# A change to a kernel

A Trainium2 kernel in raw Bass. Each change is traced through the code before it is run; then its result is given, and at the end why.

## The inputs

From the reference program:

~~~python
D_MODEL = 1024
BATCH = 1
SEQ = 256
DEPTH = 1
N_META = 16
GDN_HEADS = 8
GDN_DK = 128
GDN_DV = 128
CONV_WIDTH = 4
CHUNK = 64
ATT_HEADS = 8
ATT_KV_HEADS = 2
ATT_HD = 128
ATT_GROUP = ATT_HEADS // ATT_KV_HEADS
IDX_HEADS = 8
IDX_HD = 64
TOPK_MAX = 256
Q_BLOCK = 128
ROPE_THETA = 10000.0
D_FF = 4 * D_MODEL
EPS = 1e-6
GDN_QK_W = GDN_HEADS * GDN_DK
GDN_V_W = GDN_HEADS * GDN_DV
ATT_Q_W = ATT_HEADS * ATT_HD
ATT_KV_W = ATT_KV_HEADS * ATT_HD
SPLITS = (GDN_QK_W, GDN_QK_W, GDN_V_W, GDN_V_W, GDN_HEADS, GDN_HEADS,
          ATT_Q_W, ATT_KV_W, ATT_KV_W, IDX_HEADS * IDX_HD, IDX_HD, IDX_HEADS,
          D_MODEL, D_MODEL)
N_IN = sum(SPLITS)
GRID_W = 64
CTX_LEN = 256
N_HEADS = 8
HEAD_DIM = D_MODEL // 16
QK_W = N_HEADS * 2 * HEAD_DIM
V_W = N_HEADS * 2 * HEAD_DIM
ATTN_SCALE = HEAD_DIM ** -0.5
ROT_FREQS = HEAD_DIM // 4
ROPE_BASE = 10000.0
LAMBDA_STD = 0.1
F_GROUPS = 4
F_GROUP_DIM = D_MODEL // 8
F_W = F_GROUPS * F_GROUP_DIM
Q_OFF = 0
K_OFF = Q_OFF + QK_W
def setup_inputs(seed=0):
    out = dict(first_inputs(seed))
    for name, value in second_inputs(seed + 1).items():
        if name != "x":
            out[name + "_2"] = value
    return out
def setup_inputs(seed=0):
    import zlib
    import numpy as np
    out = dict(_drawn_inputs(seed))
    spreads = {}
    factors = {'gdn_norm': 3.819,
     'post_mix_norm': 3.606,
     'pre_mlp_norm': 4.044,
     'post_mlp_norm': 4.626,
     'ctx_2': 3.254,
     'b_mod_2': 4.923,
     'norm1_g_2': 8.0,
     'norm2_g_2': 8.0,
     'lam_q1_2': 64.0,
     'lam_k1_2': 8.0,
     'lam_q2_2': 8.0,
     'lam_k2_2': 7.838,
     'subln_g_2': 44.262,
     'b_router_group_2': 8.0,
     'b_router_expert_2': 25.706,
     'final_g_2': 23.389}
    for name, (base, spread) in spreads.items():
        noise = np.random.default_rng([zlib.crc32(name.encode()), seed]).standard_normal(out[name].shape)
        drawn = base * np.exp(spread * noise) if base else spread * noise
        out[name] = __import__('jax').numpy.asarray(drawn.astype(out[name].dtype))
    for name, factor in factors.items():
        out[name] = (out[name] * factor).astype(out[name].dtype)
    return out
~~~

## The kernel

This version passes the check below. Parts that the changes do not touch are left out, as marked.

~~~python
import math
from contextlib import ExitStack
import concourse.bass as bass
import numpy as np
from concourse import mybir
D = 1024
KT = D // 128
META = 16
SEQ = 256
T = META + SEQ
H = 8
CH = 128
# ... lines 13 to 18 left out
CTX = 256
DFF = 4096
FT = DFF // 128
EPS = 1e-6
N_EXP = 16
# ... lines 24 to 26 left out
PAIRS = N_EXP // 2
CAP = 64
UNIT_COLS = 256
SLOTS = 6
# ... lines 31 to 33 left out
MOD_TILES = 6 * D // 128
# ... lines 35 to 38 left out
    at, out = 0, {}
# ... lines 40 to 49 left out
SM, SM_W = _layout([("g_pre_mix", KT), ("g_post_mix", KT), ("g_pre_mlp", KT), ("g_post_mlp", KT),
# ... lines 51 to 55 left out
def weight_order():
    order = [("gk", u) for u in range(4)] + [("gv", u) for u in range(4)] + [("gq", u) for u in range(4)]
# ... lines 58 to 77 left out
    for pair in range(PAIRS):
# ... lines 79 to 87 stand in the diff
MORE = 11
EXPERT_SLOTS = SLOTS + MORE
MAX_EXTRA = PAIRS * (SEQ // CAP - 1)
# ... lines 91 to 94 left out
        self.eng, self.sem, self.n = eng, sem, 0
# ... lines 96 to 98 left out
    def settle(self):
        self.eng.wait_ge(self.sem, self.n)
class Banks:
    def __init__(self, full, free):
        self.full, self.free = full, free
        self.turn, self.filled, self.freed = 0, [0] * 8, [0] * 8
        self.at, self.full_when, self.free_when = {}, {}, {}
    def take(self, name, drains, bank=None):
        if bank is None:
            bank = self.turn % 8
            self.turn += 1
        before = self.freed[bank]
        self.freed[bank] += drains
        self.at[name] = bank
        self.free_when[name] = self.freed[bank]
        return bank, before
    def fill(self, name):
        bank = self.at[name]
# ... lines 117 to 119 left out
def build(nc, stream, h_in, ctx_in, c1_in, c2_in, sm_in, ws_in, wr_in, lam_in, out):
    f32 = mybir.dt.float32
    ALU, ACT, AX = mybir.AluOpType, mybir.ActivationFunctionType, mybir.AxisListType.X
    mul, add, sub = ALU.mult, ALU.add, ALU.subtract
    top = ExitStack()
    with top:
        def sb(stack, name, *shape):
            return stack.enter_context(nc.sbuf_tensor(name, list(shape), f32))
        def sbr(stack, name, *shape):
            return stack.enter_context(nc.sbuf_tensor(name, list(shape), mybir.dt.float32r))
        def sem(name):
            return top.enter_context(nc.semaphore(name))
        with ExitStack() as same:
            ring_low = sbr(same, "ring_low", 128, SLOTS, KT * UNIT_COLS)
        ring = sb(top, "ring", 128, SLOTS, KT * UNIT_COLS)
        c1 = sb(top, "c1", 128, C1_W)
        sm = sb(top, "sm", 128, SM_W)
        hT = sb(top, "hT", 128, KT, SEQ)
        modT = sb(top, "modT", 128, MOD_TILES, 2)
        silu_c = sb(top, "silu_c", 128, KT, QUAD)
        mod_rows = sb(top, "mod_rows", 128, MOD_SLOTS, UNIT_COLS)
        a1 = sb(top, "a1", 128, KT, 2)
        a2 = sb(top, "a2", 128, KT)
# ... lines 143 to 148 stand in the diff
            return c1[0:rows, a:a + w]
        def small(name):
            a, w = SM[name]
            return sm[:, a:a + w]
        ident, upper = cst("ident"), cst("upper")
        ones, eps = sb(top, "ones", 128, 128)[:, :], sb(top, "eps", 128, 1)[:, :]
# ... lines 155 to 163 left out
            nT = sb(mixer, "nT", 128, KT, T)
# ... lines 165 to 175 left out
                vc = sb(m, "vc", 128, H, T)
                qc = sb(m, "qc", 128, H, T)
# ... lines 178 to 215 left out
        with ExitStack() as m:
            ctxT = sb(m, "ctxT", 128, KT, CTX)
            with ExitStack() as early:
                _first = sb(early, "before_nM", 128, (FT - KT // 2) * 2 * SEQ)
                nM = sb(early, "nM", 128, KT, SEQ)
            up = sbr(m, "up", 128, FT, 2, SEQ)
            with ExitStack() as outer:
                mix = sb(outer, "mix", 128, KT, SEQ)
                sq = sb(outer, "sq", 128, KT, SEQ)
            nMs = sbr(m, "nMs", 128, KT, 2, SEQ)
            hidden_now = sb(m, "hidden_now", 128, 2, 512)
        with ExitStack() as m:
            q2 = sb(m, "q2", 128, H, SEQ)
            with ExitStack() as same:
                with ExitStack() as also:
                    merged2_low = sbr(also, "merged2_low", 128, KT, SEQ)
# ... lines 232 to 234 left out
                sq_heads = sb(same, "sq_heads", 128, KT, SEQ)
# ... lines 236 to 242 left out
                sq1 = sb(same, "sq1", 128, KT, SEQ)
# ... lines 244 to 254 left out
                hcl_plain = sb(same, "hcl_plain", 128, 4, KT, SEQ)
# ... lines 256 to 258 left out
            h2 = sb(m, "h2", 128, KT, SEQ)
# ... lines 260 to 276 left out
            more = sb(m, "more", 128, MORE, KT * UNIT_COLS)
# ... lines 278 to 281 left out
        psum = [top.enter_context(nc.psum_tensor(f"bank{b}", [128, 512], f32)) for b in range(8)]
        banks = Banks([sem(f"bank_full{b}") for b in range(8)], [sem(f"bank_free{b}") for b in range(8)])
        unit_loaded = [sem(f"unit_loaded{s}") for s in range(SLOTS)]
# ... lines 285 to 291 stand in the diff
        block = top.enter_context(nc.Block())
        def ring_unit(g):
            return g % SLOTS, g // SLOTS + 1
# ... lines 295 to 302 stand in the diff
        def expert_place(n, i):
# ... lines 304 to 318 left out
        def full(eng, name):
            eng.wait_ge(*banks.full_when[name])
            return psum[banks.at[name]]
        def free(name):
            return banks.free[banks.at[name]]
        def emptied(eng, name, but=0):
            eng.wait_ge(banks.free[banks.at[name]], banks.free_when[name] - but)
        ones_ready = sem("ones_ready")
        sq_ready = sem("sq_ready")
        silu_ready = sem("silu_ready")
        sig_ready = sem("sig_ready")
        nT_ready = sem("nT_ready")
# ... lines 331 to 343 left out
        nmax_ready = sem("nmax_ready")
# ... lines 345 to 351 stand in the diff
        hcl_ready = sem("hcl_ready")
        roped2_ready = sem("roped2_ready")
        heads_ready = sem("heads_ready")
        merged2_ready = sem("merged2_ready")
        h2_ready = sem("h2_ready")
# ... lines 357 to 370 left out
        norm_ready = sem("norm_ready")
        norm_high_ready = sem("norm_high_ready")
# ... lines 373 to 385 left out
        scattered = sem("scattered")
        out_ready = sem("out_ready")
# ... lines 388 to 418 left out
        @block.tensor
# ... lines 420 to 427 stand in the diff
            def by_k(s, cols=UNIT_COLS):
                return ring[:, s, :].rearrange("p (k n) -> p k n", n=cols)
            def take(name, drains=1, bank=None):
                b, before = banks.take(name, drains, bank)
                if before:
                    pe.wait_ge(banks.free[b], before)
                return psum[b]
            def done(name, ins):
                ins.then_inc(banks.fill(name), 1)
            def group(dst, pairs):
# ... lines 438 to 456 stand in the diff
                s, cnt = unit(kind, u)
                d = SPLIT[(kind, u)]
                pe.wait_ge(high_ready, d + 1)
# ... lines 460 to 468 stand in the diff
                    for j in range(2):
                        w = high_w[:, k, j * 128:(j + 1) * 128]
# ... lines 471 to 476 stand in the diff
                        last = nc.tensor.matmul(into[j], low_w[:, k, j * 128:(j + 1) * 128], high_x(k), start=False, stop=(k == KT - 1), skip_group_check=True)
                    if j == 0 and len(names) == 2:
                        done(names[0], last)
                last.then_inc(unit_used[s], 1)
                banks.full_when[names[-1]] = (unit_used[s], cnt)
# ... lines 482 to 489 left out
            def mod_columns(a, b):
                emptied(pe, ("mod_row", b - 1))
                dst = take(("mod", a))
                for t in range(2 * (b - a)):
# ... lines 494 to 515 stand in the diff
            pe.wait_ge(ws_loaded, 16)
# ... lines 517 to 601 left out
            for n in range(len(LEVEL_ITEMS)):
                level_p(n)
# ... lines 604 to 610 stand in the diff
            done("meta_v", nc.tensor.matmul(dst[:, 0:128], metas[:, 9, :], metas[:, 7, :], start=True, stop=True))
# ... lines 612 to 654 left out
# ... lines 655 to 661 stand in the diff
# ... lines 662 to 718 left out
            for u in range(4):
                split_tiles("gate_b", u, tokens(nT_high), tokens(nT_low), SEQ, [("gate_b", u)])
                split_tiles("bd", u, whole(y_dsa_high), whole(y_dsa_low), SEQ, [("bd", u)],
# ... lines 722 to 734 stand in the diff
                split_tiles("up", u, lambda k: nMs[:, k, 0, :], lambda k: nMs[:, k, 1, :], SEQ, [("up", u)],
# ... lines 736 to 741 stand in the diff
                    s, cnt, d, (high_w, low_w) = split_unit("down", cp * 4 + kg)
                    if cp == 0:
                        pe.wait_ge(up_ready, 4 * kg + 4)
                    for k in range(KT):
                        for j in range(2):
# ... lines 747 to 752 stand in the diff
                            last = nc.tensor.matmul(dst[:, j * SEQ:(j + 1) * SEQ], low_w[:, k, j * 128:(j + 1) * 128], up[:, kg * KT + k, 0, :],
                                                    start=False, stop=(kg == 3 and k == KT - 1), skip_group_check=True)
# ... lines 755 to 771 stand in the diff
                return lambda k: hcl[:, part, k, :]
# ... lines 773 to 775 left out
                split_tiles("q2", u, lat(0), lat(1), SEQ, [("q2", u)], lambda k: pe.wait_ge(hcl_ready, k + 1) if u == 0 else None)
# ... lines 777 to 842 left out
            for n in range(len(ATT) + 3):
# ... lines 844 to 849 left out
                if 1 <= n <= len(ATT):
# ... lines 851 to 857 stand in the diff
            for half in range(2):
# ... lines 859 to 890 left out
# ... lines 891 to 906 stand in the diff
# ... lines 907 to 934 left out
            def gather(count):
                pe.wait_ge(pick_ready, count * 8 + 4)
                for ft in range(KT):
# ... lines 938 to 950 stand in the diff
                    half_rows(n, again, 2 * q, psum[q // 2][:, (q % 2) * 256:(q % 2 + 1) * 256], xs, KT, UNIT_COLS)
                if not first:
                    scatter(count - 1)
                pe.wait_ge(hid_rows_ready, count + 1)
# ... lines 955 to 970 left out
# ... lines 971 to 988 stand in the diff
                    sp.dma_start(ring[:, s, :], stream[i * SLOTS + s]).then_inc(unit_loaded[s], 16)
            s_last, n_last = ring_unit(ORDER.index(("wo2", 3)))
            sp.wait_ge(unit_used[s_last], n_last)
# ... lines 992 to 998 left out
            with sp.Fori(0, extra) as x:
                pair = sp.value_load(plan[0:1, bass.ds(x, 1)], min_val=0, max_val=PAIRS - 1)
                for i in range(EXPERT_UNITS):
# ... lines 1002 to 1013 stand in the diff
            emptied(pool, ("GB", H - 1))
            for n, (l, g) in enumerate(LEVEL_ITEMS):
                if n >= 2:
                    pool.wait_ge(*banks.full_when[("P", n - 2)])
# ... lines 1018 to 1028 left out
        def _(act):
            step = Steps(act, act_step)
            A = nc.scalar.activation
            def evac(name, dst, width, scale=1.0):
                src = full(act, name)[0:dst.shape[0], 0:width]
                if len(dst.shape) == 3:
                    src = src.rearrange("p (a b) -> p a b", b=dst.shape[2])
                A(dst, src, ACT.Copy, scale=scale).then_inc(free(name), 1)
# ... lines 1037 to 1041 left out
            def highs(end):
                for d in range(highs_done[0], end):
                    s, n = split_place(d)
                    act.wait_ge(unit_loaded[s], 16 * n)
                    if d >= 2:
                        split_used(act, d - 2)
                    A(w_high[:, d % 2, :], ring[:, s, :], ACT.Copy).then_inc(high_ready, 1)
                    highs_done[0] = d + 1
            def after_unit(kind, u):
# ... lines 1051 to 1062 stand in the diff
                src = kc[:, i, :] if i < 8 else qc[:, 2 * (i - 8):2 * (i - 8) + 2, META:T]
# ... lines 1064 to 1199 left out
            for u in range(4):
                after_unit("gate_b", u)
                if u >= 2:
# ... lines 1203 to 1224 stand in the diff
            act.wait_ge(ctx_loaded, 16)
            for u in range(16):
# ... lines 1227 to 1229 left out
                A(hidden_now[:, u % 2, :], full(act, ("up", u))[:, :], ACT.Relu).then_inc(free(("up", u)), 1)
                emptied(act, ("up", u))
# ... lines 1232 to 1260 stand in the diff
            for k in range(KT):
                act.wait_ge(norm_ready, KT + k + 1)
                A(hcl[:, 0, k, :], hcl_plain[:, 1, k, :], ACT.Identity, bias=modT[:, k, 0:1]).then_inc(norm_high_ready, 1)
# ... lines 1264 to 1303 left out
            for half in range(2):
# ... lines 1305 to 1315 left out
                for u in pair:
                    after_unit("gate2f", u)
                    if u >= 2:
# ... lines 1319 to 1328 stand in the diff
            act.wait_ge(rexp_arg_ready, 1)
            A(rflat(80, 8), rflat(80, 8), ACT.Exp).then_inc(rexp_ready, 1)
# ... lines 1331 to 1336 left out
            def expert_pass(n, again, count):
# ... lines 1338 to 1343 left out
                for q in range(2):
                    act.wait_ge(*expert_used(n, 8 + 2 * q + 1, again))
                    A(yb[:, q * 512:(q + 1) * 512], psum[2 + q][:, :], ACT.Copy).then_inc(ys_ready, 1)
            for n in range(PAIRS):
                expert_pass(n, 0, n)
# ... lines 1349 to 1356 stand in the diff
            step = Steps(dve, dve_step)
            TT, TS, STT, CP = nc.vector.tensor_tensor, nc.vector.tensor_scalar, nc.vector.scalar_tensor_tensor, nc.vector.tensor_copy
            def split(ap, b):
                return ap.rearrange("p (a b) -> p a b", b=b)
            def over(ap, n):
                return ap.unsqueeze(1).to_broadcast([ap.shape[0], n, ap.shape[1]])
            def each(ap, n):
                return ap.unsqueeze(2).to_broadcast([ap.shape[0], ap.shape[1], n])
            def inv_rms(name, n):
                emptied(dve, name)
                step(nc.vector.reciprocal(rB[:, 0:n], root[:, 0:n]))
                step.settle()
            def scaled(dst, src, gains, n, last_sem=None):
                for k in range(KT):
                    ins = STT(dst[:, k, :], src[:, k, :], gains[:, k:k + 1], rB[:, 0:n], mul, mul)
                    if k == KT - 1 and last_sem is not None:
                        ins.then_inc(last_sem, 1)
                    else:
                        step(ins)
            lows_done = [0]
            def lows(end):
                for d in range(lows_done[0], end):
                    dve.wait_ge(high_ready, d + 1)
                    s, _n = split_place(d)
                    TT(ring_low[:, s, :], ring[:, s, :], w_high[:, d % 2, :], sub).then_inc(low_ready, 1)
                    lows_done[0] = d + 1
            def after_unit(kind, u):
                lows(prepared_after(SPLIT[(kind, u)]))
            step(nc.vector.memset(ones[:, :], 1.0))
# ... lines 1386 to 1396 stand in the diff
            def l2_norm(i):
# ... lines 1398 to 1637 left out
            for u in range(4):
# ... lines 1639 to 1647 left out
# ... lines 1648 to 1675 stand in the diff
                v = hidden_now[:, u % 2, :]
                step(TT(v, v, v, mul))
# ... lines 1678 to 1684 stand in the diff
                    step(STT(a1[:, :, :], modT[:, 8:16, :], 1.0, each(small("g_n1"), 2), add, mul))
# ... lines 1686 to 1694 stand in the diff
# ... lines 1695 to 1697 left out
# ... lines 1698 to 1720 stand in the diff
# ... lines 1721 to 1793 left out
            for u in range(4):
# ... lines 1795 to 1813 stand in the diff
# ... lines 1814 to 1937 left out
# ... lines 1938 to 1953 stand in the diff
# ... lines 1954 to 1964 left out
        at, w = C1[name]
# ... lines 1966 to 1987 left out
        at, w = C2[name]
# ... lines 1989 to 2013 left out
    for i, (kind, u) in enumerate(ORDER):
        c = slice(u * 256, (u + 1) * 256)
        if kind in offsets:
            s[i] = _unit(w_in, every, slice(offsets[kind] + c.start, offsets[kind] + c.stop))
        elif kind in offsets2:
            s[i] = _unit(w_in2, every, slice(offsets2[kind] + c.start, offsets2[kind] + c.stop))
        elif kind in whole:
# ... lines 2021 to 2037 left out
        at, w = SM[name]
# ... lines 2039 to 2082 left out
~~~

## The check

Each version is built for the chip and then run in the instruction-level simulator with its race detector on. The run must end, and the outputs must be finite and agree with the reference within bounds. A version can fail by a data race, a semaphore race, a deadlock, NaN or inf, wrong values, a read of memory that it has not written, or a refusal by the build. The simulator fills memory that was never written with NaN and refuses most reads of bytes that still belong to an earlier tile. The race detector takes semaphore waits and drains, with what follows from them, as order. Queue order serves between TensorE's matmuls and transposes, except in the row-tile case below; on another engine it does not order a compute instruction's write after an earlier compute instruction's read, whatever the distance. It also counts as data races, when nothing orders them, two engines on one PSUM bank and 32-partition quadrant, reads included; two matmuls from different row tiles of one tiling mode into one bank and quadrant; and two Pool instructions in which different Q7 cores both read or both write the same 16 partitions, the cores being counted from each operand's start partition. A wait on an engine's compute instruction covers its earlier compute instructions. Most reads of SBUF or PSUM bytes last written under another tensor's name are refused, padding included.

## Change 1, to the kernel above

~~~diff
--- before.py
+++ after.py
@@ -79,9 +79,17 @@
         order += [("e_up", 8 * pair + 4 * j + q) for q in range(4) for j in range(2)]
         order += [("e_down", 4 * pair + 2 * j + q) for q in range(2) for j in range(2)]
     return order
-ORDER = weight_order()
+def stream_order(used):
+    order = list(used)
+    for units, before in (((("up", 0), ("up", 1)), ("mod", 11)), ((("q2", 0), ("q2", 1)), ("mod", 16))):
+        for unit in units:
+            order.remove(unit)
+            order.insert(order.index(before), unit)
+    return order
+USED = weight_order()
+ORDER = stream_order(USED)
 SPLIT_KINDS = ("gz", "aq", "ak", "iq", "gate_a", "bg", "gate_b", "bd", "wo", "up", "down", "q2", "k2", "v2", "f2", "gate2a", "ao", "gate2f", "fo", "wo2")
-SPLIT_UNITS = [unit for unit in ORDER if unit[0] in SPLIT_KINDS]
+SPLIT_UNITS = [unit for unit in USED if unit[0] in SPLIT_KINDS]
 SPLIT = {unit: d for d, unit in enumerate(SPLIT_UNITS)}
 FIRST_EXPERT = ORDER.index(("e_up", 0))
 BASE = FIRST_EXPERT // SLOTS
@@ -143,6 +151,7 @@
         rB = sb(top, "rB", 128, T)
         root = sb(top, "root", 128, T)
         lam = sb(top, "lam", 128, 8)
+        warm = sb(top, "warm", 128, 1)
         wr = sb(top, "wr", 128, KT, 20)
         def cst(name, rows=128):
             a, w = C1[name]
@@ -285,7 +294,8 @@
         unit_used = [sem(f"unit_used{s}") for s in range(SLOTS)]
         more_loaded = [sem(f"more_loaded{s}") for s in range(MORE)]
         more_used = [sem(f"more_used{s}") for s in range(MORE)]
-        h_loaded, c1_loaded, sm_loaded, ws_loaded = sem("h_loaded"), sem("c1_loaded"), sem("sm_loaded"), sem("ws_loaded")
+        h_loaded = [sem(f"h_loaded{i}") for i in range(4)]
+        c1_loaded, sm_loaded, ws_loaded = sem("c1_loaded"), sem("sm_loaded"), sem("ws_loaded")
         res_loaded, ctx_loaded, c2_loaded, lam_loaded, wr_loaded = (sem("res_loaded"), sem("ctx_loaded"), sem("c2_loaded"),
                                                         sem("lam_loaded"), sem("wr_loaded"))
         act_step, dve_step, out_stored = sem("act_step"), sem("dve_step"), sem("out_stored")
@@ -295,8 +305,7 @@
         def split_place(d):
             return ring_unit(ORDER.index(SPLIT_UNITS[d]))
         def prepared_after(d):
-            nxt = [SPLIT[unit] for unit in (("up", 0), ("q2", 0)) if SPLIT[unit] > d]
-            return min([d + 3, len(SPLIT_UNITS)] + nxt)
+            return min(d + 3, len(SPLIT_UNITS))
         def split_used(eng, d):
             s, n = split_place(d)
             eng.wait_ge(unit_used[s], n)
@@ -345,7 +354,11 @@
         pexp_ready = sem("pexp_ready")
         prob_ready = sem("prob_ready")
         merged_ready = sem("merged_ready")
-        h1_ready = sem("h1_ready")
+        in_sq = sem("in_sq")
+        mix_sq = sem("mix_sq")
+        h_ready = sem("h_ready")
+        h_sq = sem("h_sq")
+        ctx_normed = sem("ctx_normed")
         nM_ready = sem("nM_ready")
         up_ready = sem("up_ready")
         lamp_ready = sem("lamp_ready")
@@ -420,8 +433,8 @@
         def _(pe):
             at = [0]
             def unit(kind, u):
-                assert ORDER[at[0]] == (kind, u), (ORDER[at[0]], kind, u)
-                s, n = at[0] % SLOTS, at[0] // SLOTS + 1
+                assert USED[at[0]] == (kind, u), (USED[at[0]], kind, u)
+                s, n = ring_unit(ORDER.index((kind, u)))
                 at[0] += 1
                 pe.wait_ge(unit_loaded[s], 16 * n)
                 return s, n
@@ -438,19 +451,16 @@
                 for i, (lhs, rhs) in enumerate(pairs):
                     last = nc.tensor.matmul(dst, lhs, rhs, start=(i == 0), stop=(i == len(pairs) - 1))
                 return last
-            def tiles_of_unit(kind, u, rhs, n, names, kt=KT, drains=1):
+            def tiles_of_unit(kind, u, rhs, n, names, k_ready):
                 s, cnt = unit(kind, u)
                 w = by_k(s)
-                if len(names) == 2:
-                    for j in range(2):
-                        dst = take(names[j], drains)
-                        last = group(dst[:, 0:n], [(w[:, k, j * 128:(j + 1) * 128], rhs[:, k, :]) for k in range(kt)])
-                        if j == 0:
-                            done(names[0], last)
-                else:
-                    dst = take(names[0], drains)
-                    for j in range(2):
-                        last = group(dst[:, j * n:(j + 1) * n], [(w[:, k, j * 128:(j + 1) * 128], rhs[:, k, :]) for k in range(kt)])
+                for j in range(2):
+                    dst = take(names[j])
+                    for k in range(KT):
+                        k_ready(k)
+                        last = nc.tensor.matmul(dst[:, 0:n], w[:, k, j * 128:(j + 1) * 128], rhs[:, k, :], start=(k == 0), stop=(k == KT - 1))
+                    if j == 0:
+                        done(names[0], last)
                 last.then_inc(unit_used[s], 1)
                 banks.full_when[names[-1]] = (unit_used[s], cnt)
             def split_unit(kind, u, cols=UNIT_COLS):
@@ -460,9 +470,9 @@
                 return s, cnt, d, [w.rearrange("p (k n) -> p k n", n=cols) for w in (w_high[:, d % 2, :], ring_low[:, s, :])]
             def low_parts(d):
                 pe.wait_ge(low_ready, d + 1)
-            def split_tiles(kind, u, high_x, low_x, n, names, k_ready=lambda k: None):
+            def split_tiles(kind, u, high_x, low_x, n, names, k_ready=lambda k: None, halfway=lambda: None, drains=1):
                 s, cnt, d, (high_w, low_w) = split_unit(kind, u)
-                dst = [take(name) for name in names]
+                dst = [take(name, drains) for name in names]
                 into = [dst[j % len(names)][:, 0:n] if len(names) == 2 else dst[0][:, j * n:(j + 1) * n] for j in range(2)]
                 for k in range(KT):
                     k_ready(k)
@@ -471,6 +481,7 @@
                         first = k == 0 and (j == 0 or len(names) == 2)
                         nc.tensor.matmul(into[j], w, high_x(k), start=first, stop=False, skip_group_check=True)
                         nc.tensor.matmul(into[j], w, low_x(k), start=False, stop=False, skip_group_check=True)
+                halfway()
                 low_parts(d)
                 for j in range(2):
                     for k in range(KT):
@@ -494,22 +505,28 @@
                     row = mod_rows[:, (a + t // 2) % MOD_SLOTS, (t % 2) * 128:(t % 2 + 1) * 128]
                     last = nc.tensor.matmul(dst[:, 2 * t:2 * t + 2], row, cst("row_sum"), start=True, stop=True)
                 done(("mod", a), last)
+            def add_blocks(name, src, n, blocks, ready):
+                if blocks[0] == 0:
+                    take(name)
+                for k in blocks:
+                    pe.wait_ge(*ready(k))
+                    last = nc.tensor.matmul(psum[banks.at[name]][:, 0:n], ones, src[:, k, :], start=(k == 0), stop=(k == KT - 1), skip_group_check=True)
+                if blocks[-1] == KT - 1:
+                    done(name, last)
             def feature_sum(name, src, n, drains=1):
                 dst = take(name, drains)
                 done(name, group(dst[:, 0:n], [(ones, src[:, k, :]) for k in range(KT)]))
-            pe.wait_ge(sq_ready, 1)
             pe.wait_ge(ones_ready, 1)
-            feature_sum("ss_in", vc[:, :, :], T)
+            add_blocks("ss_in", vc, T, range(KT), lambda k: (in_sq, k // 2 + 1))
             def l2_sum(i):
                 n = T if i < 8 else 512
-                pe.wait_ge(sq_ready, 2 + i)
+                pe.wait_ge(sq_ready, 1 + i)
                 dst = take(("l2", i), 1)
                 done(("l2", i), nc.tensor.matmul(dst[:, 0:n], ones, masked[:, i % 2, 0:n], start=True, stop=True))
-            pe.wait_ge(nT_ready, 1)
             for t in range(0, 24, 2):
                 kind = CONV_TILES[t][0]
                 u = t % 8 // 2
-                tiles_of_unit(kind, u, nT, T, [(kind, 2 * u), (kind, 2 * u + 1)])
+                tiles_of_unit(kind, u, nT, T, [(kind, 2 * u), (kind, 2 * u + 1)], k_ready=lambda k: pe.wait_ge(nT_ready, k + 1) if t == 0 else None)
                 for i in range(12):
                     if L2_AFTER[i] in (t - 4, t - 3):
                         l2_sum(i)
@@ -604,7 +621,7 @@
                 if n >= 1:
                     level_q(n - 1)
             level_q(len(LEVEL_ITEMS) - 1)
-            assert ORDER[at[0]] == ("gz", 0), ORDER[at[0]]
+            assert USED[at[0]] == ("gz", 0), USED[at[0]]
             pe.wait_ge(scan_ready, 1)
             dst = take("meta_v", 1)
             emptied(pe, ("QT", LEVEL_ITEMS.index((META_LEVELS - 1, 4))))
@@ -655,7 +672,7 @@
             pe.wait_ge(nT_low_ready, 1)
             for u in range(4):
                 split_tiles("gz", u, tokens(nT_high), tokens(nT_low), SEQ, [("gz", u)])
-            pe.wait_ge(sq_ready, 14)
+            pe.wait_ge(sq_ready, 13)
             for j in range(4):
                 dst = take(("yss", j), 1)
                 done(("yss", j), nc.tensor.matmul(dst[:, :], ones, kc[:, 2 * j:2 * j + 2, 0:SEQ], start=True, stop=True))
@@ -722,13 +739,12 @@
                             lambda k: pe.wait_ge(y_dsa_ready, k + 1) if u == 0 else None)
             for u in range(4):
                 split_tiles("wo", u, whole(merged_high), whole(merged_low), SEQ, [("wo", u)],
-                            lambda k: pe.wait_ge(merged_ready, k // 2 + 1) if u == 0 else None)
-            pe.wait_ge(sq_ready, 15)
-            feature_sum("ss_mix", sq, SEQ)
+                            lambda k: pe.wait_ge(merged_ready, k // 2 + 1) if u == 0 else None,
+                            lambda: add_blocks("ss_mix", sq, SEQ, range(6), lambda k: (mix_sq, k // 2 + 1)) if u == 3 else None)
+            add_blocks("ss_mix", sq, SEQ, range(6, KT), lambda k: (mix_sq, 4))
             for u in range(8, 11):
                 mod_unit(u)
-            pe.wait_ge(sq_ready, 16)
-            feature_sum("ss_h1", sq, SEQ)
+            add_blocks("ss_h1", sq, SEQ, range(KT), lambda k: (h_sq, k + 1))
             for u in range(11, 13):
                 mod_unit(u)
             for u in range(16):
@@ -736,6 +752,9 @@
                             lambda k: pe.wait_ge(nM_ready, k + 1) if u == 0 else None)
                 if u == 0:
                     mod_columns(8, 13)
+                    pe.wait_ge(lamp_ready, 1)
+                    lam_bank = take("lam")
+                    done("lam", nc.tensor.matmul(lam_bank[:, 0:2], ones[0:64, :], lam[0:64, 4:6], start=True, stop=True))
             for cp in range(4):
                 dst = take(("down", cp))
                 for kg in range(4):
@@ -747,6 +766,8 @@
                             for part in range(2):
                                 nc.tensor.matmul(dst[:, j * SEQ:(j + 1) * SEQ], high_w[:, k, j * 128:(j + 1) * 128], up[:, kg * KT + k, part, :],
                                                  start=(kg == 0 and k == 0 and j == 0 and part == 0), stop=False, skip_group_check=True)
+                    if cp == 3 and kg == 3:
+                        add_blocks("ss_mlp", sq, SEQ, range(6), lambda k: (mix_sq, 4 + k // 2 + 1))
                     low_parts(d)
                     for j in range(2):
                         for k in range(KT):
@@ -755,17 +776,12 @@
                     last.then_inc(unit_used[s], 1)
                 banks.full_when[("down", cp)] = (unit_used[s], cnt)
                 if cp == 0:
-                    pe.wait_ge(sq_ready, 17)
+                    pe.wait_ge(sq_ready, 14)
                     feature_sum("ss_ctx", sq, CTX)
-            pe.wait_ge(lamp_ready, 1)
-            dst = take("lam")
-            done("lam", nc.tensor.matmul(dst[:, 0:2], ones[0:64, :], lam[0:64, 4:6], start=True, stop=True))
-            pe.wait_ge(sq_ready, 18)
-            feature_sum("ss_mlp", sq, SEQ)
+            add_blocks("ss_mlp", sq, SEQ, range(6, KT), lambda k: (mix_sq, 8))
             for u in range(13, 16):
                 mod_unit(u)
-            pe.wait_ge(sq_ready, 19)
-            feature_sum("ss_x", sq1, SEQ)
+            add_blocks("ss_x", sq1, SEQ, range(KT), lambda k: (h_sq, KT + k + 1))
             for u in range(16, 18):
                 mod_unit(u)
             def lat(part):
@@ -851,7 +867,7 @@
                     transpose2(n - 1)
                 if n >= 3:
                     values2(n - 3)
-            pe.wait_ge(sq_ready, 20)
+            pe.wait_ge(sq_ready, 15)
             for j in range(4):
                 dst = take(("hss", j))
                 done(("hss", j), nc.tensor.matmul(dst[:, :], ones, sq_heads[:, 2 * j:2 * j + 2, :], start=True, stop=True))
@@ -891,16 +907,19 @@
                 banks.full_when[("fo", pair[1])] = (unit_used[s], cnt)
             for u in range(4):
                 split_tiles("wo2", u, lambda k: merged2_high[:, k, :], lambda k: merged2_low[:, k, :], SEQ, [("wo2", u)],
-                            lambda k: pe.wait_ge(merged2_ready, k // 2 + 1) if u == 0 else None)
-            pe.wait_ge(sq_ready, 21)
-            feature_sum("ss_x1", sq2, SEQ)
+                            lambda k: pe.wait_ge(merged2_ready, k // 2 + 1) if u == 0 else None,
+                            lambda: add_blocks("ss_x1", sq_heads, SEQ, range(6), lambda k: (h_sq, 2 * KT + k + 1)) if u == 3 else None, drains=0)
+            add_blocks("ss_x1", sq_heads, SEQ, range(6, KT), lambda k: (h_sq, 2 * KT + k + 1))
+            pe.wait_ge(h_ready, 3 * KT)
             for u in range(20, 24):
                 mod_unit(u)
-            pe.wait_ge(h2_ready, 1)
             pe.wait_ge(wr_loaded, 16)
             dst = take("router")
-            for qt in range(2):
-                last = group(dst[:, qt * 20:(qt + 1) * 20], [(h2[:, k, qt * 128:(qt + 1) * 128], wr[:, k, :]) for k in range(KT)])
+            for k in range(KT):
+                pe.wait_ge(h2_ready, k + 1)
+                for qt in range(2):
+                    last = nc.tensor.matmul(dst[:, qt * 20:(qt + 1) * 20], h2[:, k, qt * 128:(qt + 1) * 128], wr[:, k, :],
+                                            start=(k == 0 and qt == 0), stop=(k == KT - 1), skip_group_check=True)
             done("router", last)
             for qt in range(2):
                 for i in range(2):
@@ -938,13 +957,14 @@
                     last = group(psum[ft // 4][:, (ft % 4) * 2 * CAP:(ft % 4 + 1) * 2 * CAP],
                                  [(h2tok[:, qt, ft * 128:(ft + 1) * 128], pick[:, qt, :]) for qt in range(2)])
                 last.then_inc(gathered, 1)
-            def scatter(count):
+            def scatter(count, signal=False):
                 pe.wait_ge(ys_ready, count * 2 + 2)
                 pe.wait_ge(spread_ready, count + 1)
                 for ft in range(KT):
                     last = nc.tensor.matmul(acc[ft // 2][:, (ft % 2) * SEQ:(ft % 2 + 1) * SEQ], yb[:, ft * 128:(ft + 1) * 128], spread[:, :],
                                             start=False, stop=False, skip_group_check=True)
-                return last
+                    if signal and ft % 2:
+                        last.then_inc(scattered, 1)
             def expert_pass(n, again, count, first=False):
                 pe.wait_ge(xs_ready, count * 2 + 2)
                 for q in range(4):
@@ -971,18 +991,21 @@
             extra = extra_passes(pe)
             with pe.Fori(0, extra) as x:
                 expert_pass(PAIRS, x, x + PAIRS)
-            scatter(extra + (PAIRS - 1)).then_inc(scattered, 1)
-            pe.wait_ge(sq_ready, 22)
-            dst = take("ss_out", bank=0)
-            done("ss_out", group(dst[:, 0:SEQ], [(ones, sq2[:, k, :]) for k in range(KT)]))
+            scatter(extra + (PAIRS - 1), signal=True)
+            take("ss_out", bank=0)
+            for k in range(KT):
+                pe.wait_ge(h_sq, 3 * KT + k + 1)
+                last = nc.tensor.matmul(psum[0][:, 0:SEQ], ones, sq2[:, k, :], start=(k == 0), stop=(k == KT - 1))
+            done("ss_out", last)
         @block.sync
         def _(sp):
-            sp.dma_start(qc[:, :, :], h_in).then_inc(h_loaded, 16)
+            for i in range(4):
+                sp.dma_start(qc[:, 2 * i:2 * i + 2, :], h_in[:, 2 * i:2 * i + 2, :]).then_inc(h_loaded[i], 16)
             sp.dma_start(sm[:, :], sm_in).then_inc(sm_loaded, 16)
             for s in range(SLOTS):
-                if s == 2:
+                sp.dma_start(ring[:, s, :], stream[s]).then_inc(unit_loaded[s], 16)
+                if s == 3:
                     sp.dma_start(c1[:, :], c1_in).then_inc(c1_loaded, 16)
-                sp.dma_start(ring[:, s, :], stream[s]).then_inc(unit_loaded[s], 16)
             with sp.Fori(1, BASE) as i:
                 for s in range(SLOTS):
                     sp.wait_ge(unit_used[s], i)
@@ -1002,12 +1025,14 @@
                     sem_used, turn = expert_used(PAIRS, i, x)
                     sp.wait_ge(sem_used, turn - 1)
                     sp.dma_start(expert_weights(PAIRS, i), stream[pair * EXPERT_UNITS + (FIRST_EXPERT + i)]).then_inc(expert_loaded(PAIRS, i)[0], 16)
-            sp.wait_ge(out_ready, 1)
-            sp.dma_start(out, mix2[:, :, :]).then_inc(out_stored, 16)
-            sp.wait_ge(out_stored, 16)
+            for i in range(4):
+                sp.wait_ge(out_ready, 2 * i + 2)
+                sp.dma_start(out[:, 2 * i:2 * i + 2, :], mix2[:, 2 * i:2 * i + 2, :]).then_inc(out_stored, 16)
+            sp.wait_ge(out_stored, 64)
         @block.gpsimd
         def _(pool):
             pool.dma_start(ws[:, :], ws_in).then_inc(ws_loaded, 16)
+            pool.wait_ge(nT_ready, KT)
             pool.dma_start(hT[:, :, :], h_in[:, :, META:T]).then_inc(res_loaded, 16)
             pool.dma_start(wr[:, :, :], wr_in).then_inc(wr_loaded, 16)
             pool.dma_start(lam[0:64, 0:4], lam_in).then_inc(lam_loaded, 16)
@@ -1051,12 +1076,14 @@
                 highs(prepared_after(SPLIT[(kind, u)]))
             def rms_root(name, n, dst, width=D):
                 A(dst, full(act, name)[:, 0:n], ACT.Sqrt, bias=eps, scale=1.0 / width).then_inc(free(name), 1)
+            act.wait_ge(ones_ready, 1)
+            A(warm[:, :], eps, ACT.Sqrt)
+            for i in range(4):
+                act.wait_ge(h_loaded[i], 16)
+                A(vc[:, 2 * i:2 * i + 2, :], qc[:, 2 * i:2 * i + 2, :], ACT.Square).then_inc(in_sq, 1)
+            rms_root("ss_in", T, root[:, :])
             act.wait_ge(sm_loaded, 16)
             A(a1[:, :, :], small("c").rearrange("p (k n) -> p k n", n=2), ACT.Sigmoid).then_inc(sig_ready, 1)
-            act.wait_ge(h_loaded, 16)
-            A(vc[:, :, :], qc[:, :, :], ACT.Square).then_inc(sq_ready, 1)
-            act.wait_ge(ones_ready, 1)
-            rms_root("ss_in", T, root[:, :])
             def l2_square(i):
                 n = T if i < 8 else 512
                 act.wait_ge(silu_ready, L2_AFTER[i] % 8 + 2 if i < 8 else L2_AFTER[i] + 2)
@@ -1203,22 +1230,28 @@
                     emptied(act, ("bd", u - 2))
                 A(gate[:, u % 2, :], full(act, ("gate_b", u))[:, :], ACT.Sigmoid).then_inc(free(("gate_b", u)), 1)
                 after_unit("bd", u)
-            for u in range(4):
+            A(warm[:, :], eps, ACT.Sqrt)
+            def square_and_scale(name, i, gains):
+                bank = full(act, name)
+                A(sq[:, 2 * i:2 * i + 2, :], bank[:, :].rearrange("p (a b) -> p a b", b=SEQ), ACT.Square).then_inc(mix_sq, 1)
+                for j in range(2):
+                    k = 2 * i + j
+                    ins = A(mix[:, k, :], bank[:, j * SEQ:(j + 1) * SEQ], ACT.Copy, scale=gains[:, k:k + 1])
+                ins.then_inc(free(name), 1)
+            def square_blocks(dst, chain):
+                for k in range(KT):
+                    act.wait_ge(h_ready, chain * KT + k + 1)
+                    A(dst[:, k, :], hT[:, k, :], ACT.Square).then_inc(h_sq, 1)
+            for u in range(4):
+                square_and_scale(("wo", u), u, small("g_post_mix"))
                 after_unit("wo", u)
-                bank = full(act, ("wo", u))[:, :].rearrange("p (a b) -> p a b", b=SEQ)
-                ins = A(sq[:, 2 * u:2 * u + 2, :], bank, ACT.Square)
-                if u == 3:
-                    ins.then_inc(sq_ready, 1)
-                evac(("wo", u), mix[:, 2 * u:2 * u + 2, :], 512)
             rms_root("ss_mix", SEQ, root[:, 0:SEQ])
             for u in range(8, 11):
                 evac_mod(u)
-            act.wait_ge(h1_ready, 1)
-            A(sq[:, :, :], hT[:, :, :], ACT.Square).then_inc(sq_ready, 1)
+            square_blocks(sq, 0)
             rms_root("ss_h1", SEQ, root[:, 0:SEQ])
             for u in range(11, 13):
                 evac_mod(u)
-            highs(SPLIT[("up", 0)] + 2)
             for k in range(KT):
                 act.wait_ge(norm_ready, k + 1)
                 A(nMs[:, k, 0, :], nM[:, k, :], ACT.Copy).then_inc(norm_high_ready, 1)
@@ -1232,29 +1265,23 @@
                 A(up[:, 2 * u:2 * u + 2, 0, :], hidden_now[:, u % 2, :].rearrange("p (a b) -> p a b", b=SEQ), ACT.Square).then_inc(hid_high_ready, 1)
                 if u == 0:
                     mod_columns(8, 13)
+                    A(lam[:, 6:8], full(act, "lam")[:, 0:2], ACT.Exp).then_inc(free("lam"), 1)
             A(sq[:, :, :], ctxT[:, :, :], ACT.Square).then_inc(sq_ready, 1)
             for u in range(16):
-                after_unit("down", u)
+                if u < 15:
+                    after_unit("down", u)
                 if u == 3:
                     rms_root("ss_ctx", CTX, root[:, 0:CTX])
                 if u == 11:
                     act.wait_ge(ctx_plain_ready, 1)
                     A(hcl[:, 2, :, :], hcl_plain[:, 3, :, :], ACT.Copy).then_inc(ctx_high_ready, 1)
                 if u % 4 == 3:
-                    cp = u // 4
-                    bank = full(act, ("down", cp))[:, :].rearrange("p (a b) -> p a b", b=SEQ)
-                    ins = A(sq[:, 2 * cp:2 * cp + 2, :], bank, ACT.Square)
-                    if cp == 3:
-                        ins.then_inc(sq_ready, 1)
-                    evac(("down", cp), mix[:, 2 * cp:2 * cp + 2, :], 512)
-            A(lam[:, 6:8], full(act, "lam")[:, 0:2], ACT.Exp).then_inc(free("lam"), 1)
-            act.wait_ge(h1_ready, 2)
+                    square_and_scale(("down", u // 4), u // 4, small("g_post_mlp"))
+            after_unit("down", 15)
             rms_root("ss_mlp", SEQ, root[:, 0:SEQ])
             for u in range(13, 16):
                 evac_mod(u)
-            highs(SPLIT[("q2", 0)] + 2)
-            act.wait_ge(h1_ready, 3)
-            A(sq1[:, :, :], hT[:, :, :], ACT.Square).then_inc(sq_ready, 1)
+            square_blocks(sq1, 1)
             rms_root("ss_x", SEQ, root[:, 0:SEQ])
             for u in range(16, 18):
                 evac_mod(u)
@@ -1319,10 +1346,10 @@
                         emptied(act, ("fo", u - 2))
                     A(gate2[:, 2 + u % 2, :], full(act, ("gate2f", u))[:, :], ACT.Sigmoid).then_inc(free(("gate2f", u)), 1)
                 after_unit("fo", half)
+            A(warm[:, :], eps, ACT.Sqrt)
             for u in range(4):
                 after_unit("wo2", u)
-            emptied(act, ("wo2", 3))
-            A(sq2[:, :, :], hT[:, :, :], ACT.Square).then_inc(sq_ready, 1)
+            square_blocks(sq_heads, 2)
             rms_root("ss_x1", SEQ, root[:, 0:SEQ])
             for u in range(20, 24):
                 evac_mod(u)
@@ -1349,8 +1376,8 @@
             extra = extra_passes(act)
             with act.Fori(0, extra) as x:
                 expert_pass(PAIRS, x, x + PAIRS)
-            act.wait_ge(h1_ready, 4)
-            A(sq2[:, :, :], hT[:, :, :], ACT.Square).then_inc(sq_ready, 1)
+            A(warm[:, :], eps, ACT.Sqrt)
+            square_blocks(sq2, 3)
             rms_root("ss_out", SEQ, root[:, 0:SEQ])
         @block.vector
         def _(dve):
@@ -1386,11 +1413,11 @@
             step(nc.vector.memset(silu_c[:, :, :], 0.0))
             nc.vector.memset(eps, EPS).then_inc(ones_ready, 1)
             dve.wait_ge(sm_loaded, 16)
+            inv_rms("ss_in", T)
+            for k in range(KT):
+                STT(nT[:, k, :], qc[:, k, :], small("g_pre_mix")[:, k:k + 1], rB[:, 0:T], mul, mul).then_inc(nT_ready, 1)
             dve.wait_ge(sig_ready, 1)
-            step.settle()
             TT(silu_c[:, :, 0:2], small("c").rearrange("p (k n) -> p k n", n=2), a1[:, :, :], mul).then_inc(silu_ready, 1)
-            inv_rms("ss_in", T)
-            scaled(nT, qc, small("g_pre_mix"), T, nT_ready)
             def silu(t):
                 dve.wait_ge(sig_ready, t + 2)
                 TT(conv_dst(t), conv_dst(t), scr[:, t % 2, 0:T], mul).then_inc(silu_ready, 1)
@@ -1648,28 +1675,36 @@
                 step.settle()
                 TT(merged_low[:, 2 * u:2 * u + 2, :], block, merged_high[:, 2 * u:2 * u + 2, :], sub).then_inc(merged_ready, 1)
                 after_unit("bd", u)
-            for u in range(4):
+            for u in range(3):
                 after_unit("wo", u)
+            def add_to_stream():
+                def scale_block(k):
+                    step(TT(mix[:, k, :], mix[:, k, :], rB[:, 0:SEQ], mul))
+                    return step.n
+                scaled_at = scale_block(0)
+                for k in range(KT):
+                    following = scale_block(k + 1) if k + 1 < KT else None
+                    dve.wait_ge(dve_step, scaled_at)
+                    TT(hT[:, k, :], hT[:, k, :], mix[:, k, :], add).then_inc(h_ready, 1)
+                    scaled_at = following
             dve.wait_ge(res_loaded, 16)
             inv_rms("ss_mix", SEQ)
-            scaled(mix, mix, small("g_post_mix"), SEQ)
-            step.settle()
-            TT(hT[:, :, :], hT[:, :, :], mix[:, :, :], add).then_inc(h1_ready, 1)
+            add_to_stream()
             inv_rms("ss_h1", SEQ)
-            dve.wait_ge(h1_ready, 1)
             gains = small("g_pre_mlp")
-            for k in range(KT):
-                STT(nM[:, k, :], hT[:, k, :], gains[:, k:k + 1], rB[:, 0:SEQ], mul, mul).then_inc(norm_ready, 1)
-            for k in range(KT):
-                dve.wait_ge(norm_high_ready, k + 1)
-                TT(nMs[:, k, 1, :], nM[:, k, :], nMs[:, k, 0, :], sub).then_inc(nM_ready, 1)
+            for k in range(KT + 1):
+                if k < KT:
+                    STT(nM[:, k, :], hT[:, k, :], gains[:, k:k + 1], rB[:, 0:SEQ], mul, mul).then_inc(norm_ready, 1)
+                if k:
+                    dve.wait_ge(norm_high_ready, k)
+                    TT(nMs[:, k - 1, 1, :], nM[:, k - 1, :], nMs[:, k - 1, 0, :], sub).then_inc(nM_ready, 1)
+            after_unit("wo", 3)
             dve.wait_ge(lam_loaded, 16)
             step(TT(lam[0:64, 4:5], lam[0:64, 0:1], lam[0:64, 1:2], mul))
             TT(lam[0:64, 5:6], lam[0:64, 2:3], lam[0:64, 3:4], mul).then_inc(lamp_ready, 1)
             def mod_bias(a, b):
                 emptied(dve, ("mod", {16: 6, 40: 18, 48: 20}[b]))
                 step(TT(modT[:, a:b, :], modT[:, a:b, :], each(small("b_mod")[:, a:b], 2), add))
-            lows(SPLIT[("up", 0)] + 2)
             for u in range(16):
                 after_unit("up", u)
                 dve.wait_ge(hid_high_ready, u + 1)
@@ -1678,7 +1713,8 @@
                 step.settle()
                 TT(up[:, 2 * u:2 * u + 2, 1, :], split(v, SEQ), up[:, 2 * u:2 * u + 2, 0, :], sub).then_inc(up_ready, 1)
             for u in range(16):
-                after_unit("down", u)
+                if u < 15:
+                    after_unit("down", u)
                 if u == 2:
                     mod_bias(0, 16)
                     step.settle()
@@ -1686,9 +1722,9 @@
                 if u == 5:
                     inv_rms("ss_ctx", CTX)
                     dve.wait_ge(ctx_loaded, 16)
-                    TT(ctxT[:, :, :], ctxT[:, :, :], over(rB[:, 0:CTX], KT), mul).then_inc(h1_ready, 1)
+                    TT(ctxT[:, :, :], ctxT[:, :, :], over(rB[:, 0:CTX], KT), mul).then_inc(ctx_normed, 1)
                 if u == 8:
-                    dve.wait_ge(h1_ready, 2)
+                    dve.wait_ge(ctx_normed, 1)
                     for k in range(KT):
                         ins = TS(hcl_plain[:, 3, k, :], ctxT[:, k, :], a1[:, k, 1:2], modT[:, k, 1:2], mul, add)
                         if k == KT - 1:
@@ -1698,23 +1734,21 @@
                 if u == 12:
                     dve.wait_ge(ctx_high_ready, 1)
                     TT(hcl[:, 3, :, :], hcl_plain[:, 3, :, :], hcl[:, 2, :, :], sub).then_inc(ctx_low_ready, 1)
-            inv_rms("ss_mlp", SEQ)
-            emptied(dve, ("down", 3))
-            scaled(mix, mix, small("g_post_mlp"), SEQ)
-            step.settle()
-            TT(hT[:, :, :], hT[:, :, :], mix[:, :, :], add).then_inc(h1_ready, 1)
             emptied(dve, "lam")
             step(TT(lam[:, 4:5], lam[:, 7:8], lam[:, 6:7], sub))
             step(TS(small("subln"), small("subln"), 1.0 - LAM_INIT, None, mul))
             step.settle()
             step(TS(lam[:, 5:6], lam[:, 4:5], -LAM_INIT, None, add))
-            lows(SPLIT[("q2", 0)] + 2)
+            inv_rms("ss_mlp", SEQ)
+            add_to_stream()
             inv_rms("ss_x", SEQ)
-            for k in range(KT):
-                STT(hcl_plain[:, 1, k, :], hT[:, k, :], a1[:, k, 0:1], rB[:, 0:SEQ], mul, mul).then_inc(norm_ready, 1)
-            for k in range(KT):
-                dve.wait_ge(norm_high_ready, KT + k + 1)
-                STT(hcl[:, 1, k, :], hcl_plain[:, 1, k, :], modT[:, k, 0:1], hcl[:, 0, k, :], add, sub).then_inc(hcl_ready, 1)
+            for k in range(KT + 1):
+                if k < KT:
+                    STT(hcl_plain[:, 1, k, :], hT[:, k, :], a1[:, k, 0:1], rB[:, 0:SEQ], mul, mul).then_inc(norm_ready, 1)
+                if k:
+                    dve.wait_ge(norm_high_ready, KT + k)
+                    STT(hcl[:, 1, k - 1, :], hcl_plain[:, 1, k - 1, :], modT[:, k - 1, 0:1], hcl[:, 0, k - 1, :], add, sub).then_inc(hcl_ready, 1)
+            after_unit("down", 15)
             for u in range(4):
                 after_unit("q2", u)
             dve.wait_ge(c2_loaded, 16)
@@ -1795,19 +1829,17 @@
                 bank = full(dve, ("wo2", u))
                 for j in range(2):
                     k = 2 * u + j
-                    ins = STT(hT[:, k, :], bank[:, j * SEQ:(j + 1) * SEQ], modT[:, 16 + k, 0:1], hT[:, k, :], mul, add)
-                    if j == 1:
-                        ins.then_inc(free(("wo2", u)), 1)
-            emptied(dve, ("wo2", 3))
+                    STT(hT[:, k, :], bank[:, j * SEQ:(j + 1) * SEQ], modT[:, 16 + k, 0:1], hT[:, k, :], mul, add).then_inc(h_ready, 1)
             inv_rms("ss_x1", SEQ)
-            scaled(h2, hT, a2, SEQ)
-            step.settle()
+            def normed_block(k):
+                step(STT(h2[:, k, :], hT[:, k, :], a2[:, k:k + 1], rB[:, 0:SEQ], mul, mul))
+                return step.n
+            normed_at = normed_block(0)
             for k in range(KT):
-                ins = TS(h2[:, k, :], h2[:, k, :], modT[:, 24 + k, 0:1], None, add)
-                if k == KT - 1:
-                    ins.then_inc(h2_ready, 1)
-                else:
-                    step(ins)
+                following = normed_block(k + 1) if k + 1 < KT else None
+                dve.wait_ge(dve_step, normed_at)
+                TS(h2[:, k, :], h2[:, k, :], modT[:, 24 + k, 0:1], None, add).then_inc(h2_ready, 1)
+                normed_at = following
             nc.vector.memset(yb[:, 0:512], 0.0).then_inc(yb_cleared, 1)
             for j in range(4):
                 step(nc.vector.memset(rflat(300 + j, 1), float(4 - j)))
@@ -1938,16 +1970,12 @@
             for qt in range(2):
                 for j in range(2):
                     nc.vector.memset(pick[:, qt, j * CAP:(j + 1) * CAP], 0.0).then_inc(pick_ready, 1)
-            dve.wait_ge(scattered, 1)
             for k in range(KT):
-                ins = STT(hT[:, k, :], psum[4 + k // 2][:, (k % 2) * SEQ:(k % 2 + 1) * SEQ], modT[:, 40 + k, 0:1], hT[:, k, :], mul, add)
-                if k == KT - 1:
-                    ins.then_inc(h1_ready, 1)
-                else:
-                    step(ins)
-            step.settle()
+                dve.wait_ge(scattered, k // 2 + 1)
+                STT(hT[:, k, :], psum[4 + k // 2][:, (k % 2) * SEQ:(k % 2 + 1) * SEQ], modT[:, 40 + k, 0:1], hT[:, k, :], mul, add).then_inc(h_ready, 1)
             inv_rms("ss_out", SEQ)
-            scaled(mix2, hT, small("g_final"), SEQ, out_ready)
+            for k in range(KT):
+                STT(mix2[:, k, :], hT[:, k, :], small("g_final")[:, k:k + 1], rB[:, 0:SEQ], mul, mul).then_inc(out_ready, 1)
 def _freqs(dim):
     return (10000.0 ** (-(np.arange(0, dim, 2) / dim))).astype(np.float32)
 def _rotation(block):
~~~

### Trace

1. The hunks in order.
- ORDER: `up` 0 and 1 go before `mod` 11, and `q2` 0 and 1 before `mod` 16. USED keeps the PE order.
- New `warm` tile.
- `h_loaded` becomes four semaphores.
- `prepared_after` loses its stops.
- `h1_ready` is replaced by `in_sq`, `mix_sq`, `h_ready`, `h_sq` and `ctx_normed`.
- PE: `unit`, `tiles_of_unit`, `split_tiles` (halfway, drains) and `add_blocks` change; `sq_ready` is renumbered; `lam` moves after `up` 0; the router is interleaved; `scattered` counts four.
- SP: loads and stores are split, and `c1` loads later. Pool waits on `nT_ready`.
- ACT: squares go by block, `square_and_scale` is new, `Exp` moves.
- DVE: `add_to_stream` and the normed loops are interleaved; `wo2` has no drains.

2. Ring order. With `wo` 3 at position p, ORDER runs mod 8, 9, 10 at p+1 to p+3, `up` 0 at p+4, `up` 1 at p+5, mod 11 at p+6 and mod 12 at p+7. With SLOTS = 6, `up` 0 follows `wo` 1 (p-2) in its slot, and `up` 1 follows `wo` 2. Mod 11 follows `wo` 3, and mod 12 follows mod 8. Can use order differ from load order within a slot? Same-slot units are six apart and the move is two places, so counts agree with `ring_unit(ORDER.index(...))`. `q2` 0 follows `down` 13 and `q2` 1 follows `down` 14 likewise.

3. Highs and lows. ACT's `after_unit("wo", 2)` ends at d+3 and so prepares `up` 0, needing only `wo` 2 used. `after_unit("wo", 3)` prepares `up` 1, needing `wo` 3. DVE does `after_unit` for `wo` 0 to 2, so the low part of `wo` 3 is made at u = 1 and that of `up` 0 at u = 2. Does PE's halfway wait inside `wo` 3 close a cycle? It needs `mix_sq` 3, given by `square_and_scale` for `wo` 2, which ACT issues before that `after_unit`. There is no cycle.

4. The end of `down`. At u = 14 ACT prepares `q2` 0 after PE has used `down` 14. PE in `down` 15 waits for `mix_sq` 7: four from `wo`, three from `down` 0 to 2, issued at u = 3, 7, 11. `down` 15's low part comes from DVE at u = 13. ACT's `after_unit("down", 15)` then waits on a unit that completes. DVE's low part of `q2` 1 comes later, and `q2` 0 does not need it.

5. `sq_ready`. Twelve l2 squares give 1 to 12, yss 13, ctx 14 and hss 15. The waits `1 + i`, 13, 14 and 15 agree. `mix_sq` ends at 8; `h_ready` and `h_sq` end at 32.

6. The start. ACT waits `ones_ready` before `warm` and squares each pair after its own `h_loaded[i]`. PE waits `k // 2 + 1` and DVE's `inv_rms("ss_in", T)` follows ACT's root, so the DMA into `qc` is ordered for DVE. The removed `step.settle()` ordered the `silu_c` memset before its second write; `inv_rms` settles between them. `sm_loaded` is still awaited by both readers.

7. `lam`. PE now waits `lamp_ready` after `up` 0. DVE gives it after the low part of `up` 1, whose high part ACT made before the norm; no PE step past `up` 0 is needed. Its bank is its own, and `Exp` writes `lam[:, 6:8]` before DVE's `emptied(dve, "lam")`.

8. Mix and sq share bytes with `nMs` (8 + 8 KiB under 16 KiB). ACT writes `nMs` after `norm_ready`, which follows `inv_rms("ss_h1", SEQ)` and every add. DVE's low write waits for `norm_high_ready`, so it also follows its own reads of `mix`. In the `down` phase, `rms_root("ss_ctx", ...)` precedes the write of `sq` for `down` 0.

9. Removed waits. `emptied(dve, ("down", 3))`: ACT's root of ss_mlp comes after its `mix` writes, and a wait on it covers them. `act.wait_ge(h1_ready, 2)` protected `root`: `ctx_plain_ready` at u = 11 follows DVE's ss_ctx reciprocal, so that order remains.

10. `add_to_stream`: each add waits `dve_step` for its own `scale_block` value, and DVE alone raises that count. The rB writes for ss_h1 and ss_x follow `h_ready` through ACT and PE. `normed_block` has the same form.

11. `wo2` with `drains=0`: does a later matmul overwrite a bank DVE still reads? The takes are `wo2` 0 to 3, ss_x1, mod 20, 21, 22, 23, so mod 23 is the first to reach `wo2` 0's bank. Before it stands `pe.wait_ge(h_ready, 3 * KT)`, which is 24, all eight DVE reads. That closes it.

12. ss_x1 now squares into `sq_heads`. ACT writes block 0 at `h_ready` 17, while PE may still read `merged2_low` for `wo2` 2 and 3. Do they share bytes? `merged2_low` sits in `also`, nested in `same`, and `sq_heads` comes after it in `same`. Three lines between are left out, and whether they hold it clear is not shown. Before this, the square waited for `wo2` 3 to be drained. The same question holds for `sq2` beside `yb` and `spread` in the last scatter, and for `sq1` beside `mix`; those placements are left out too.

13. Router: one start at k = 0, qt = 0 clears the bank bits, and qt = 1 overwrites where they are clear. By the Trainium skill's PSUM page, a write without the first flag overwrites a clear bit and adds on a set one, so interleaving disjoint columns is sound.

14. The end. `scattered` rises on odd ft, so bank 4 + k//2 is finished when DVE reads it, and PE writes the next bank. `out_ready` 2i+2 covers each stored pair, and 64 is four DMAs. `warm` is never read; its rewrites are separated by chains through other engines. The new operands are legal: ACT reads PSUM and takes a [128,1] scale from `sm`.

15. Counts, banks and waits close. The riskiest access is ACT's early write of `sq_heads` during `wo2`. On the printed reads alone, `sq_heads` is otherwise last read for hss, and no printed line proves an overlap. The forecast is a pass, with a data race on shared bytes as the main alternative.

Verdict before the run: it passes the check (chance of passing: 62 in 100).

### Result

The version failed with a data race.

~~~text
RaceCondition: Single-core race (core 0)
WRITE(more) without proper synchronization with prior op WRITE(sq_heads) which is Activation instruction #607, but this WRITE is only synchronized with Activation instructions through #606. The current op is SDMA packets on HWDGE queue of SP (qSPDynamicHW) engines 0,1,2,3,4,5,6,7,8,9,10,11,12,13,14,15 (#140 on engine 0).
Prior Instruction I-10565 : ACT Activation wait:S[h_ready]>=23 out=[dt.float32@sq_heads_set+1536:[[2048, 128], [1, 256]]] in=[dt.float32@hT_set+1536:[[2048, 128], [1, 256]], 0, 1, 0] func=ActivationFunctionType.Square  update:S[h_sq]++1
Current Instruction I-8724 :  SP DMACopy out=[dt.float32@more_set+4096:[[22528, 128], [1, 2048]]] in=[dt.float32@stream_set+36700160:[[2048, 128], [1, 2048]]] queue=qSPDynamicHW mode=Copy oob_is_err=True cce_op=AluOpType.bypass single_packet=False ant_dge_precooked=True  update:S[more_loaded2]+=16
~~~

## Trying a fix

SP's DMA into `more` slot 2 (4096 / 2048, `more_loaded2`) collides with Activation #607, which writes `sq_heads` block 6 (1536 / 256) after `h_ready` 23. SP's printed gate is `unit_used` of `wo2` 3. PE's halfway `add_blocks` in that unit waits `h_sq` only for blocks 0 to 5, so the gate covers ACT through block 5, which is #606. Blocks 6 and 7 are squared, and summed by PE, outside it. The fault was set off by `square_blocks(sq_heads, 2)`, which reuses bytes that `more` takes over. With the squares kept in `sq_heads`, the repair must hold SP until PE has read block 7. Waiting for `ss_x1` covers both squares and their reads; `h_sq` alone would leave the reads open. Going back to `sq2` would put early squares on a placement not shown.

~~~diff
--- before.py
+++ after.py
@@ -1013,4 +1013,5 @@
             s_last, n_last = ring_unit(ORDER.index(("wo2", 3)))
             sp.wait_ge(unit_used[s_last], n_last)
+            full(sp, "ss_x1")
             for g in list(range(SLOTS, EXPERT_SLOTS)) + list(range(SLOTS)) + list(range(EXPERT_SLOTS, PAIRS * EXPERT_UNITS)):
                 n, i = divmod(g, EXPERT_UNITS)
~~~

The `ss_x1` signal follows PE's last read of `sq_heads`, hence all eight squares, so the `more` loads are ordered after both. No deadlock is expected: the sum needs `wo2` 3, DVE's adds and ACT's squares, and the mod units come after it. Later increments of that bank semaphore follow the counted one on PE. No space changes. The main risk is a hidden second race, likeliest at the end, where `sq2` is written while PE still reads `yb` and `spread`. Chance of passing: 73 in 100.

The patched version passed the check.

The pass confirms that waiting for `ss_x1` closes the race and brings no deadlock; no chip ran it. It cures the fault and keeps the change's early squares in `sq_heads`. It gives up an overlap: SP's later copies, those into `more` slots clear of the squares included, now wait for the last sums. The pass also showed no race at the last scatter, the forecast's main risk.

## Why change 1 failed

By the check's rule, a read or write of reused bytes must be ordered before their next write. A wait on a PE compute instruction covers PE's earlier ones and what those waited for, not work that PE waits for later.

Before the change, `sq_heads` was last read for `hss`, ahead of `wo2` on PE, so SP's wait for `wo2` 3 covered every use. The squares for `ss_x1` went to `sq2`, after `emptied(act, ("wo2", 3))`.

A chip could be harmed too: by the Trainium skill's architecture overview, unsynchronised access to the same memory is a real hazard. Weights or squares could be overwritten (not run). That the missing order is reported as a race is the checker's rule.

The trace in hindsight. Step 12 chose the right tile and asked about the wrong neighbour. It also looked at the wrong end of the chain, as step 15 did in calling the early write the riskiest: it was a late write that raced. It tested `sq_heads` only against `merged2_low` inside `same`, and step 15 then held that "no printed line proves an overlap". What went unasked is what takes the bytes once `same` closes: `more` is printed at the outer level after it, and `more` alone is 11 × 2048 × 4 bytes = 88 KiB per partition.

"`sq_heads` is otherwise last read for hss" was treated as reassurance, but that earlier last read is what had made SP's wait for `wo2` 3 enough; the new squares and sums are later uses. Step 15's opening, that "waits close", was false for SP's loads into `more`. No step visited SP's `sp.wait_ge(unit_used[s_last], n_last)` either, or set it beside `range(6)` in the `halfway` call; the patched version adds its wait right after that line. Step 5's total of 32 for `h_sq` is right but says nothing of that order.

To carry over. When a change gives a nested-stack tile a later use, list the tiles allocated after that stack closes that can share its bytes, and check for each that its first write there, DMA included, is ordered after the last new write and read, or its last read and write there before the first new write.
